# Index projection: part of the adaLN shift-column sums moved from the Vector engine to TensorE, with new column space in the column PSUM bank

A Trainium2 kernel in raw Bass, reviewed for correctness before it was run.

## The reference

~~~python
import math
import jax, jax.numpy as jnp
from jax import lax
import numpy as np
D_MODEL = 1024
BATCH = 1
SEQ = 2048
DEPTH = 1
CHUNK = 64
Q_BLOCK = 128
A_HEADS = 4
A_DH = D_MODEL // 16
B_HEADS = 8
B_DH = D_MODEL // 16
IDX_HEADS = 16
IDX_DH = 64
TOPK_MAX = 256
D_FF = 4 * D_MODEL
EPS = 1e-6
D_MIX = A_HEADS * 2 * A_DH + B_HEADS * B_DH
IN_SIZES = (A_HEADS * 2 * A_DH, A_HEADS * 2 * A_DH, A_HEADS * 2 * A_DH,
            B_HEADS * B_DH, B_DH, B_DH,
            IDX_HEADS * IDX_DH, IDX_DH, IDX_HEADS)
N_IN = sum(IN_SIZES)
kernel_name = "hybrid_diffattn_dsa_adaln_block"
def rmsnorm(x, g):
    xf = x.astype(jnp.float32)
    y = xf * lax.rsqrt(jnp.mean(xf * xf, axis=-1, keepdims=True) + EPS)
    return y.astype(x.dtype) * g
def alibi_slopes(n):
    return jnp.asarray(2.0 ** (-8.0 * np.arange(1, n + 1, dtype=np.float32) / n), dtype=jnp.float32)
def chunk_allowed(q_pos, k_pos):
    return k_pos[None, :] < (q_pos[:, None] // CHUNK + 1) * CHUNK
def split_columns(proj):
    offsets = []
    acc = 0
    for size in IN_SIZES[:-1]:
        acc += size
        offsets.append(acc)
    return jnp.split(proj, offsets, axis=-1)
def diff_attention_block(q1, q2, k1, k2, v, lam, lam_init, subln_g, q_pos, slopes):
    L = k1.shape[1]
    k_pos = jnp.arange(L, dtype=jnp.int32)
    dist = jnp.abs(q_pos[:, None] - k_pos[None, :]).astype(jnp.float32)
    bias = jnp.where(chunk_allowed(q_pos, k_pos)[None],
                     -slopes[:, None, None] * dist[None], -jnp.inf)
    scale = A_DH ** -0.5
    s1 = jnp.einsum('bqhd,bkhd->bhqk', q1, k1).astype(jnp.float32) * scale + bias
    s2 = jnp.einsum('bqhd,bkhd->bhqk', q2, k2).astype(jnp.float32) * scale + bias
    attn = jax.nn.softmax(s1, axis=-1) - lam.astype(jnp.float32) * jax.nn.softmax(s2, axis=-1)
    o = jnp.einsum('bhqk,bkhv->bqhv', attn.astype(v.dtype), v)
    o = rmsnorm(o, subln_g) * (1.0 - lam_init)
    return o.reshape(o.shape[0], o.shape[1], -1)
def dsa_block(q, k, v, q_idx, k_idx, w_idx, q_pos, slopes, topk):
    L = k.shape[1]
    k_pos = jnp.arange(L, dtype=jnp.int32)
    rel = jax.nn.relu(jnp.einsum('bqhd,bkd->bqhk', q_idx, k_idx))
    score = jnp.einsum('bqh,bqhk->bqk', w_idx, rel).astype(jnp.float32)
    score = jnp.where(chunk_allowed(q_pos, k_pos)[None], score, -jnp.inf)
    kk = min(topk, L)
    top_val, top_idx = lax.top_k(score, kk)
    valid = top_val > -jnp.inf
    k_sel = jax.vmap(lambda kb, ib: kb[ib])(k, top_idx)
    v_sel = jax.vmap(lambda vb, ib: vb[ib])(v, top_idx)
    logits = jnp.einsum('bqhd,bqkd->bhqk', q, k_sel).astype(jnp.float32) * (B_DH ** -0.5)
    dist = jnp.abs(q_pos[None, :, None] - top_idx).astype(jnp.float32)
    logits = logits - slopes[None, :, None, None] * dist[:, None]
    logits = jnp.where(valid[:, None], logits, -jnp.inf)
    p = jax.nn.softmax(logits, axis=-1)
    o = jnp.einsum('bhqk,bqkd->bqhd', p.astype(v_sel.dtype), v_sel)
    return o.reshape(o.shape[0], o.shape[1], -1)
def setup_inputs(seed: int = 0) -> dict:
    key = jax.random.key(seed)
    ks = jax.random.split(key, 16)
    nrm = jax.random.normal
    f32 = jnp.float32
    return {
        "x": nrm(ks[0], (BATCH, SEQ, D_MODEL), f32),
        "c": nrm(ks[1], (BATCH, D_MODEL), f32),
        "norm1_g": 1.0 + 0.02 * nrm(ks[2], (DEPTH, D_MODEL), f32),
        "norm2_g": 1.0 + 0.02 * nrm(ks[3], (DEPTH, D_MODEL), f32),
        "w_ada": nrm(ks[4], (DEPTH, D_MODEL, 6 * D_MODEL), f32) * D_MODEL ** -0.5,
        "b_ada": 0.02 * nrm(ks[5], (DEPTH, 6 * D_MODEL), f32),
        "w_in": nrm(ks[6], (DEPTH, D_MODEL, N_IN), f32) * D_MODEL ** -0.5,
        "lam_q1": 0.1 * nrm(ks[7], (DEPTH, A_DH), f32),
        "lam_k1": 0.1 * nrm(ks[8], (DEPTH, A_DH), f32),
        "lam_q2": 0.1 * nrm(ks[9], (DEPTH, A_DH), f32),
        "lam_k2": 0.1 * nrm(ks[10], (DEPTH, A_DH), f32),
        "subln_g": 1.0 + 0.02 * nrm(ks[11], (DEPTH, 2 * A_DH), f32),
        "w_out": nrm(ks[12], (DEPTH, D_MIX, D_MODEL), f32) * D_MIX ** -0.5,
        "w_ff1": nrm(ks[13], (DEPTH, D_MODEL, D_FF), f32) * D_MODEL ** -0.5,
        "w_ff2": nrm(ks[14], (DEPTH, D_FF, D_MODEL), f32) * D_FF ** -0.5,
        "final_g": 1.0 + 0.02 * nrm(ks[15], (D_MODEL,), f32),
    }
def reference(x, c, norm1_g, norm2_g, w_ada, b_ada, w_in, lam_q1, lam_k1, lam_q2, lam_k2,
              subln_g, w_out, w_ff1, w_ff2, final_g):
    B, S, _ = x.shape
    topk = min(TOPK_MAX, S // 4)
    slopes_a = alibi_slopes(A_HEADS)
    slopes_b = alibi_slopes(B_HEADS)
    pos = jnp.arange(S, dtype=jnp.int32)
    cond = jax.nn.silu(c)
    for l in range(DEPTH):
        lam_init = 0.8 - 0.6 * math.exp(-0.3 * l)
        mod = jnp.einsum('bd,de->be', cond, w_ada[l]) + b_ada[l]
        sh1, sc1, g1, sh2, sc2, g2 = [m[:, None, :] for m in jnp.split(mod, 6, axis=-1)]
        h = rmsnorm(x, norm1_g[l]) * (1.0 + sc1) + sh1
        proj = jnp.einsum('bsd,de->bse', h, w_in[l])
        aq, ak, av, bq, bk, bv, iq, ik, iw = split_columns(proj)
        aq = aq.reshape(B, S, A_HEADS, 2, A_DH)
        ak = ak.reshape(B, S, A_HEADS, 2, A_DH)
        av = av.reshape(B, S, A_HEADS, 2 * A_DH)
        bq = bq.reshape(B, S, B_HEADS, B_DH)
        iq = iq.reshape(B, S, IDX_HEADS, IDX_DH)
        iw = iw * (IDX_HEADS * IDX_DH) ** -0.5
        lam = (jnp.exp(jnp.sum(lam_q1[l] * lam_k1[l])) - jnp.exp(jnp.sum(lam_q2[l] * lam_k2[l]))
               + lam_init)
        blocks = []
        for i in range(S // Q_BLOCK):
            q0, q_end = i * Q_BLOCK, (i + 1) * Q_BLOCK
            q_pos = pos[q0:q_end]
            oa = diff_attention_block(aq[:, q0:q_end, :, 0], aq[:, q0:q_end, :, 1],
                                      ak[:, :q_end, :, 0], ak[:, :q_end, :, 1], av[:, :q_end],
                                      lam, lam_init, subln_g[l], q_pos, slopes_a)
            ob = dsa_block(bq[:, q0:q_end], bk[:, :q_end], bv[:, :q_end],
                           iq[:, q0:q_end], ik[:, :q_end], iw[:, q0:q_end],
                           q_pos, slopes_b, topk)
            blocks.append(jnp.concatenate([oa, ob], axis=-1))
        mix = jnp.concatenate(blocks, axis=1)
        x = x + g1 * jnp.einsum('bsm,md->bsd', mix, w_out[l])
        h2 = rmsnorm(x, norm2_g[l]) * (1.0 + sc2) + sh2
        ff = jnp.einsum('bsf,fd->bsd',
                        jnp.square(jax.nn.relu(jnp.einsum('bsd,df->bsf', h2, w_ff1[l]))), w_ff2[l])
        x = x + g2 * ff
    return rmsnorm(x, final_g)
_drawn_inputs = setup_inputs
def setup_inputs(seed=0):
    import zlib
    import numpy as np
    out = dict(_drawn_inputs(seed))
    spreads = {}
    factors = {'norm2_g': 10.555,
     'lam_q1': 37.576,
     'lam_k1': 59.432,
     'lam_q2': 33.307,
     'lam_k2': 53.107,
     'subln_g': 7.725,
     'final_g': 7.947}
    for name, (base, spread) in spreads.items():
        noise = np.random.default_rng([zlib.crc32(name.encode()), seed]).standard_normal(out[name].shape)
        drawn = base * np.exp(spread * noise) if base else spread * noise
        out[name] = __import__('jax').numpy.asarray(drawn.astype(out[name].dtype))
    for name, factor in factors.items():
        out[name] = (out[name] * factor).astype(out[name].dtype)
    return out
~~~

## The kernel before

This version passed the check below.

Parts that the change does not touch are left out, as marked.

~~~python
import math
from contextlib import ExitStack
import concourse.bass as bass
from concourse import mybir
F32 = mybir.dt.float32
F32R = mybir.dt.float32r
I32 = mybir.dt.int32
U8 = mybir.dt.uint8
I8 = mybir.dt.int8
ALU = mybir.AluOpType
ACT = mybir.ActivationFunctionType
AX = mybir.AxisListType
P = 128
SEQ = 2048
DM = 1024
KT = DM // P
FF = 4 * DM
NB = SEQ // P
GT = 512
NG = SEQ // GT
DH = 64
A_HEADS, B_HEADS, I_HEADS = 4, 8, 16
N_IN = 3280
CT = (N_IN + P - 1) // P
LAST_COLS = N_IN - (CT - 1) * P
R_AQ, R_AK, R_AV, R_BQ, R_BK, R_BV, R_IQ, R_IK, R_IW = 0, 512, 1024, 1536, 2048, 2112, 2176, 3200, 3264
TOPK = min(256, SEQ // 4)
EPS = 1e-6
LAM_INIT = 0.8 - 0.6 * math.exp(0.0)
BIG = 1e30
SLOPE_A = [2.0 ** (-8.0 * (h + 1) / A_HEADS) for h in range(A_HEADS)]
SLOPE_B = [2.0 ** (-8.0 * (h + 1) / B_HEADS) for h in range(B_HEADS)]
IW_SCALE = (I_HEADS * DH) ** -0.5
TOPK_ROUNDS = 24
SHIFT_EXP = -12.0 * math.log(2.0)
SCH = 1024
QU = 3
TR = 3
PT = 3
INDEX_SLACK = 0.0636
REST_FROM, REST_PACE, ROUNDS, INDEX_MASK = 132.07, 8.185, -26.461, 168.05
INDEX_PLACES = dict(index=-10.95, relu=-518.06, add=-25.25, chain0=-91.79, chain1=-87.39, keep=-319.67, split=239.2,
                    lo=191.27, mm=29.75, evac=-79.21, evac_lo=-185.88, store=-387.22, kept_mask=-566.03,
                    weights=-221.42, vload=-82.91, ahead=56.8, vturn=-270.56, vcopy=-9.75)
ATT_SLACK = 0.1614
SCORES_AHEAD = 0.22
PLACES = dict(score=0.03, read=-3.29, exp=66.07, combine=-2.58, turn=-0.11, turned=-79.89, pv=0.26, out=-108.45,
              back=-88.77, backed=66.65, bias=38.40, search=-35.69, fetch=-21.49, keep=31.52, store=-45.68,
              chosen=29.67)
SEARCHES, ROUND = {12: 218.07, 13: 629.63, 14: 200.49, 15: 228.54}, -2.25
MASK_AT, MASK_STEP = 6.84, -26.95
INDEX_TILES = [17, 18, 19, CT - 1, 20, 21, 22, 23, 24]
assert sorted(INDEX_TILES) == list(range(R_IQ // P, CT))
SPLIT = 12
def bc(ap, n=P):
    return ap.partition_broadcast(n)
class Scratch:
    def __init__(self, nc):
        def t(name, shape):
            return nc.dram_tensor("dram_" + name, shape, F32, kind="Internal").ap()
# ... lines 61 to 65 left out
        self.masks = nc.dram_tensor("dram_masks", [NB, P, SEQ], U8, kind="Internal").ap()
# ... lines 67 to 71 left out
KEY_TILES = [*range(R_AK // P, R_AK // P + 4), R_BK // P, CT - 1]
# ... lines 73 to 82 left out
class Keep:
    def __init__(self, nc, ctx):
        def sb(name, shape, dt=F32):
            return ctx.enter_context(nc.sbuf_tensor(name, shape, dt))
# ... lines 87 to 99 left out
class Early:
    def __init__(self, nc, over):
        def sb(name, shape, dt=F32):
            return over.enter_context(nc.sbuf_tensor("early_" + name, shape, dt))
# ... lines 104 to 107 left out
        self.second = sb("second", [P, SEQ])
        self.queries = sb("queries", [P, QU, 2, 2, 2, P], F32R)
        self.diagonal = sb("diagonal", [P, GT])
        self.low = sb("low", [P, GT])
        self.ka = sb("ka", [P, 2 * A_HEADS, SEQ], F32R)
        self.rank = sb("rank", [P, SEQ])
        self.rank_kept = None
        self.ranks_kept = 0
def index_projection(nc, keep, scr, x, w_in, ht_hi, ht_lo, xt_first, ada_first, lamt, w_early, rest, c, norm1_g, norm2_g, w_ada, b_ada,
                     lam_q1, lam_k1, lam_q2, lam_k2):
    EC = 6 * DM // GT
    FIRST_CHUNKS = (2, 3, 0, 1)
    CHUNKS = FIRST_CHUNKS + tuple(range(4, EC))
    KH = KT // 2
    B_SH1, B_SC1, B_G1, B_SH2, B_SC2, B_G2 = range(0, 6 * KT, KT)
    VEC, TURNED = 64, 256
    ada_view = w_ada[0].rearrange("(p k) e -> p k e", k=KT)
    w_view = w_in[0].rearrange("(k p) e -> p k e", p=P)
    x_view = x[0].rearrange("(g t p) d -> g p t d", p=P, t=GT // P)
    TG = GT // P
    EV = 2
    WS = 3
    PB = 3
    EARLY = 3
    ADA_FROM = EARLY * NG - 2
    NI = len(INDEX_TILES)
    def stored_by(n):
        return sum(16 * stores_of(INDEX_TILES[order[m][0]]) for m in range(n % EV, n, EV))
    order = [(i, g) for g in range(NG) for i in range(EARLY)]
    order += [(i, g) for i in range(EARLY, NI) for g in range(NG)]
    through = [1 + max(n for n, (i, _) in enumerate(order) if i == tile) for tile in range(NI)]
    with ExitStack() as ctx:
        def sb(name, shape, dt=F32):
            return ctx.enter_context(nc.sbuf_tensor(name, shape, dt))
        def sem(name):
            return ctx.enter_context(nc.semaphore(name))
        xt_second = sb("xt", [P, TG, DM])
        ada = sb("ada_w", [P, 2, KH, GT])
        acc = sb("ada_sums", [P, 2, GT])
        vec = sb("ada_vectors", [P, P])
        vcol = sb("ada_vector_cols", [P, P])
        mcol = sb("ada_cols", [P, KT])
        gcol = sb("gate_cols", [P, P])
        grow = sb("gate_rows", [2 * KT, P])
        ccol = sb("ccol", [P, KT])
        ecol = sb("ecol", [P, KT])
        cond = sb("cond", [P, KT])
        ones = sb("ones", [P, 2])
        lamj = sb("lamj", [P, DH])
# ... lines 157 to 166 left out
        tps = ctx.enter_context(nc.psum_tensor("tps", [P, 4, GT], F32))
        ps = ctx.enter_context(nc.psum_tensor("ps", [P, PB, GT], F32))
        cps = ctx.enter_context(nc.psum_tensor("col_psum", [P, GT], F32))
# ... lines 170 to 185 left out
        s_ehi = sem("s_evac_hi")
        s_elo = sem("s_evac_lo")
        s_st = [sem(f"s_stored{n}") for n in range(EV)]
        s_sc = sem("s_scales")
        s_c = sem("s_c_in")
        s_lin = sem("s_lam_in")
        s_vec = sem("s_vectors_in")
        s_exp = sem("s_c_exp")
        s_lam = sem("s_lam")
        s_id = sem("s_ident")
        s_ones = sem("s_ones")
        s_ada = [[sem(f"s_ada{at}_in{n}") for n in range(2)] for at in range(len(FIRST_CHUNKS))]
        s_rest = [sem(f"s_ada_rest_in{n}") for n in range(2)]
        s_acc = sem("s_ada_summed")
        s_col = sem("s_ada_cols")
        s_vt = sem("s_vectors_turned")
        s_v = sem("s_dve_step")
        s_cols = sem("s_norm1_cols")
        s_gc = sem("s_gate_cols")
        s_gt = sem("s_gates_turned")
        s_gr = sem("s_gate_rows")
        s_gate = sem("s_gate_out")
        s_rw = sem("s_rest_first_in")
        s_rwh = sem("s_rest_first_hi")
        def xt(g):
            return xt_second if g % 2 else xt_first
        def ada_in(at, h):
            if at in (1, 2, 3):
                return ada_first[:, at - 1, h * KH:(h + 1) * KH, :]
            return ada[:, h]
        def junk(g):
# ... lines 217 to 224 left out
        with nc.Block(no_gpsimd_drain=True) as block:
            @block.gpsimd
            def _(pool):
# ... lines 228 to 233 left out
                def load_ada(at):
                    for h in range(2):
                        pool.wait_ge(s_acc, KT * (at - 1) + KH * (h + 1))
                        e = CHUNKS[at]
                        pool.dma_start(ada[:, h], ada_view[:, h * KH:(h + 1) * KH, e * GT:(e + 1) * GT]).then_inc(s_rest[h], 16)
                nc.gpsimd.memset(keep.ident[:], 0.0).then_inc(s_id, 1)
                pool.wait_ge(s_id, 1)
# ... lines 241 to 265 left out
            def _(sp):
                sp.dma_start(ccol[:], c.rearrange("o (p k) -> p (o k)", k=KT)).then_inc(s_c, 16)
                for at, e in enumerate(FIRST_CHUNKS):
                    if at == 2:
                        sp.dma_start(xt(0)[:], x_view[0]).then_inc(s_x[0], 16)
                    for h in range(2):
                        sp.dma_start(ada_in(at, h), ada_view[:, h * KH:(h + 1) * KH, e * GT:(e + 1) * GT]
                                     ).then_inc(s_ada[at][h], 16)
                for i in (1, 2):
                    tile = INDEX_TILES[i]
# ... lines 276 to 287 left out
            def _(act):
# ... lines 289 to 306 left out
                def squares(g, tiles):
                    act.wait_ge(s_x[g % 2], 16 * (g // 2 + 1))
                    if g == 1:
                        act.wait_ge(s_acc, 2 * KT)
                    for t in tiles:
                        if g or t:
# ... lines 313 to 350 left out
                for g in range(1, NG):
                    evac(EARLY * (g - 1))
                    first_parts(g, range(0, KH))
                    if g + 1 < NG:
                        squares(g + 1, range(0, 2))
                    evac(EARLY * g - 2)
                    first_parts(g, range(KH, KT))
                    if g + 1 < NG:
                        squares(g + 1, range(2, TG))
# ... lines 360 to 371 left out
            def _(dve):
# ... lines 373 to 382 left out
                    if ada_after(n) is not None:
                        for h in range(2):
                            ada_sums(ada_after(n), h)
                step = [0]
                def then(ins):
                    step[0] += 1
                    ins.then_inc(s_v, 1)
                    dve.wait_ge(s_v, step[0])
                def ada_sums(at, h, between=None):
                    if at < 4:
                        dve.wait_ge(s_ada[at][h], 16)
                    else:
                        dve.wait_ge(s_rest[h], 16 * (at - 3))
                    if h == 0 and at >= 2:
                        dve.wait_ge(s_col, at - 1)
                    for k in range(h * KH, (h + 1) * KH):
                        if between and k == (h + 1) * KH - 2:
                            between()
                        if k == 0:
                            ins = nc.vector.tensor_scalar(acc[:, at % 2, :], ada_in(at, h)[:, k % KH, :], cond[:, k:k + 1], None,
                                                          ALU.mult)
                        else:
                            dve.wait_ge(s_acc, KT * at + k)
                            ins = nc.vector.scalar_tensor_tensor(out=acc[:, at % 2, :], in0=ada_in(at, h)[:, k % KH, :],
                                                                 scalar=cond[:, k:k + 1], in1=acc[:, at % 2, :],
                                                                 op0=ALU.mult, op1=ALU.add)
                        ins.then_inc(s_acc, 1)
                def sums_of(block, dst):
                    return nc.vector.tensor_tensor(dst, cps[:, block:block + KT], vcol[:, block:block + KT], ALU.add)
                def norm_cols(n, scale_block, shift_block, done):
                    dve.wait_ge(s_col, done)
                    then(sums_of(scale_block, mcol[:]))
                    nc.vector.scalar_tensor_tensor(out=keep.cols[:, 2 * n, :], in0=mcol[:], scalar=1.0,
                                                   in1=vcol[:, (6 + n) * KT:(7 + n) * KT], op0=ALU.add, op1=ALU.mult)
                    return sums_of(shift_block, keep.cols[:, 2 * n + 1, :])
                nc.vector.memset(ones[:], 1.0).then_inc(s_ones, 1)
                nc.vector.memset(vec[DH:P, :], 0.0).then_inc(s_ones, 1)
                nc.vector.memset(gcol[:], 0.0).then_inc(s_ones, 1)
                nc.vector.memset(scale[0:DH], 1.0).then_inc(s_sc, 1)
                nc.vector.memset(scale[DH:P], IW_SCALE).then_inc(s_sc, 1)
                dve.wait_ge(s_exp, 1)
                then(nc.vector.tensor_scalar(ecol[:], ecol[:], 1.0, None, ALU.add))
                then(nc.vector.reciprocal(ecol[:], ecol[:]))
                then(nc.vector.tensor_tensor(cond[:], ccol[:], ecol[:], ALU.mult))
                def lambdas():
                    dve.wait_ge(s_lin, 64)
# ... lines 429 to 448 left out
                def activations(g):
                    for k in range(KT + 1):
                        n = g * KT + k
                        if g == 0 and k == 1:
                            split_w(0)
                        if k == KH:
                            if g:
                                evac(EARLY * g - 2)
# ... lines 457 to 469 left out
                ada_sums(0, 0)
                dve.wait_ge(s_vt, 1)
                nc.vector.tensor_copy(vcol[:], cps[:, VEC:VEC + P])
                ada_sums(0, 1)
                lambdas()
                for h in range(2):
                    ada_sums(1, h)
                dve.wait_ge(s_exp, 2)
                nc.vector.scalar_tensor_tensor(out=keep.neg_lam[:], in0=lams[:, 3:4], scalar=-LAM_INIT,
                                               in1=lams[:, 2:3], op0=ALU.add, op1=ALU.subtract)
                ada_sums(2, 0)
                variance(0)
                ada_sums(2, 1, lambda: inverse(0))
                for h in range(2):
                    ada_sums(3, h)
                norm_cols(0, B_SC1, B_SH1, 4).then_inc(s_cols, 1)
                dve.wait_ge(s_cols, 1)
                activations(0)
                split_w(2)
                norms(1)
                for g in range(1, NG):
                    evac(EARLY * (g - 1))
                    activations(g)
                    if g + 1 < NG:
                        norms(g + 1)
                    evac(EARLY * g - 1)
                split_w(EARLY)
                dve.wait_ge(s_sc, 2)
                for n in range(EARLY * NG - EARLY, len(order)):
                    evac(n)
                    i, g = order[n]
                    if i >= EARLY and g == 0 and i + 1 < NI:
                        split_w(i + 1)
                    if n == len(order) - 3:
# ... lines 504 to 508 left out
                        dve.wait_ge(s_gt, 1)
                        nc.vector.tensor_copy(grow[:], cps[0:2 * KT, TURNED:TURNED + P]).then_inc(s_gr, 1)
            @block.tensor
            def _(pe):
                def unit(n, i, g):
# ... lines 514 to 516 left out
                    for k in range(KT):
                        if i == 0:
                            pe.wait_ge(s_hl, KT * g + k + 1)
                        for a, b in ((w_hi, ht_hi), (w_hi, ht_lo), (w_lo, ht_hi)):
                            mm = nc.tensor.matmul(ps[:, n % PB, :], a[:, i % WS, k, :], b[:, g, k, :],
                                                  start=(m == 0), stop=(m == 3 * KT - 1))
                            m += 1
                    mm.then_inc(s_mm, 1)
                def turn(g, part, halves=(0, 1)):
                    pe.wait_ge(s_xn, TG * (g + 1))
                    first = part * KT // 2
                    for k in range(first + halves[0] * KT // 4, first + (halves[-1] + 1) * KT // 4):
                        n = g * KT + k
                        if n >= 4:
                            pe.wait_ge(s_uo if k % 2 else s_ue, (n - 4) // 2 + 1)
                        for t in range(TG):
                            tr = nc.tensor.transpose(tps[:, k % 4, t * P:(t + 1) * P],
                                                     xt(g)[:, t, k * P:(k + 1) * P], keep.ident[:])
                        tr.then_inc(s_tp, 1)
                def columns(at):
                    pe.wait_ge(s_acc, KT * (at + 1))
                    for j in range(GT // P):
                        col = CHUNKS[at] * (GT // P) + j
                        mm = nc.tensor.matmul(cps[:, col:col + 1], acc[:, at % 2, j * P:(j + 1) * P], ones[:, 0:1],
                                              start=True, stop=True)
                    mm.then_inc(s_col, 1)
                pe.wait_ge(s_id, 2)
                pe.wait_ge(s_vec, 48)
                pe.wait_ge(s_ones, 3)
                nc.tensor.matmul(cps[:, VEC:VEC + P], vec[:], keep.ident[:], start=True, stop=True).then_inc(s_vt, 1)
                for at in range(3):
                    columns(at)
                turn(0, 0, (0,))
                columns(3)
                turn(0, 0, (1,))
                turn(0, 1)
                for n, (i, g) in enumerate(order):
                    if ada_after(n - 3) is not None:
                        columns(ada_after(n - 3))
                    if n == len(order) - 1:
                        pe.wait_ge(s_gc, 1)
                        nc.tensor.matmul(cps[:, TURNED:TURNED + P], gcol[:], keep.ident[:], start=True,
                                         stop=True).then_inc(s_gt, 1)
                    if i < EARLY:
                        if g == 0:
                            pe.wait_ge(s_wlo, i + 1)
                        unit(n, i, g)
                        part = i - 1 if g == 0 else i
                        if g + 1 < NG and part in (0, 1):
# ... lines 566 to 570 left out
REST_TILES = list(range(INDEX_TILES[0]))
FULL_TILES = range(R_AV // P, R_AV // P + 4)
IQU = 3
EARLY_KEYS, EARLY_UNITS = 7, 3
FIRST_LOADS = 10.0
class Engines:
    SEEN = dict(PE=0.055, ACT=0.037, DVE=0.035, Q=0.1)
    WINDOW, RISES, FALLS = 3.413, 0.87, 0.42
# ... lines 579 to 586 left out
    def run(self, job, begin):
        cost = job.cost
        if job.engine == "PE":
# ... lines 590 to 598 left out
            self.before = job
            while begin >= self.window + self.WINDOW:
                self.close_window()
            if self.half:
                cost *= 2
            at, end = begin, begin + cost
            while end > self.window + self.WINDOW:
                self.used += self.window + self.WINDOW - max(at, self.window)
                self.close_window()
# ... lines 608 to 620 left out
def indexing_streams():
    streams = dict(index=[], relu=[], add=[], chain0=[], chain1=[], keep=[], split=[], lo=[], mm=[], evac=[], evac_lo=[],
                   store=[], kept_mask=[], weights=[], vload=[], ahead=[], vturn=[], vcopy=[])
    def put(stream, job):
# ... lines 625 to 629 left out
    for k, b in enumerate(range(2, NB)):
# ... lines 631 to 652 left out
        if b >= SPLIT:
            freed.append(put("keep", Step("keep", "Q", 0.55, 4.0, k + 1, [(add, 0.0)], block=b, k=k, n=n)))
            continue
        chain = f"chain{k % 2}"
        more = dict(block=b, k=k)
# ... lines 658 to 679 left out
    for i, tile in enumerate(REST_TILES):
        weights = []
        if i:
            after = [(loaded, 0.0)] + ([(units[4 * (i - 1) - 1], 0.0)] if i >= 2 else [])
            split = put("split", Step("split", "ACT", 0.946, 0.12, REST_FROM + REST_PACE * (i - 1.5), after, tile=tile, n=i))
            lows.append(put("lo", Step("lo", "DVE", 1.135, 0.09, REST_FROM + REST_PACE * (i - 1.5), [(split, 0.0)],
                                       tile=tile, n=i)))
            weights = [(lows[-1], 0.0)]
# ... lines 688 to 719 left out
def indexing_plan():
# ... lines 721 to 723 left out
    def ready(job):
# ... lines 725 to 731 left out
        return t
    while True:
        best = None
        for name, jobs in streams.items():
            if at[name] == len(jobs):
                continue
            job = jobs[at[name]]
            t = ready(job)
            if t is None:
                continue
            begin = max(t, engines.clock[job.engine])
            order = (int(begin / INDEX_SLACK), job.key)
# ... lines 744 to 759 left out
def indexing(nc, keep, scr, w_in, ht_hi, ht_lo, rest, before, early):
# ... lines 761 to 770 left out
    with ExitStack() as ctx:
        def sb(name, shape, dt=F32):
            return ctx.enter_context(nc.sbuf_tensor(name, shape, dt))
        def sem(name):
            return ctx.enter_context(nc.semaphore(name))
# ... lines 776 to 796 left out
        sps = ctx.enter_context(nc.psum_tensor("isps", [P, 2, SCH], F32))
        ps = ctx.enter_context(nc.psum_tensor("r_ps", [P, 4, GT], F32))
# ... lines 799 to 804 left out
        s_relu = sem("s_relu2")
        s_acc = sem("s_index_summed")
        s_thr = [sem(f"s_threshold{n}") for n in range(2)]
        s_cnt = [sem(f"s_counted{n}") for n in range(2)]
        s_mask = sem("s_masked")
        s_mst = [sem(f"s_mask_stored{n}") for n in range(2)]
        s_kept = [sem(f"s_rank_kept{n}") for n in range(3)]
        s_v = sem("s_dve_chain2")
        s_w = sem("s_rest_w_in")
        s_whi = sem("s_rest_w_hi")
# ... lines 815 to 826 left out
        TK_NT, TK_N, TK_G, TK_R, TK_LO, TK_HI, TK_NEED, TK_T = range(8)
# ... lines 828 to 830 left out
        with nc.Block(no_gpsimd_drain=True) as block:
# ... lines 832 to 850 left out
            def _(pool):
# ... lines 852 to 904 left out
                for job in plan:
# ... lines 906 to 921 left out
                    elif job.kind == "keep":
                        pool.wait_ge(s_acc, job.n)
                        length = P * (job.block + 1)
                        pool.dma_start(scr.ranks[job.block - SPLIT, :, 0:length],
# ... lines 926 to 942 left out
                early.rank_kept, early.ranks_kept = s_kept[(NB - 3) % 3], kept[(NB - 3) % 3]
            @block.tensor
            def _(pe):
                def turn_iw():
                    pe.wait_ge(s_iwt, 32)
                    for part in range(2):
                        for n in range(NB - 2):
                            at = part * GT + n * I_HEADS
                            tr = nc.tensor.transpose(sps[:, 1, at:at + I_HEADS], iw_rows[part][:, n * P:(n + 1) * P],
                                                     keep.ident[0:I_HEADS, 0:I_HEADS])
                    tr.then_inc(s_iwp, 1)
                seen = -1
                for job in plan:
                    if job.kind == "score":
# ... lines 957 to 966 left out
                        for a in range(0, job.width, GT):
                            b = min(a + GT, job.width)
                            for part in range(2):
                                mm = nc.tensor.matmul(sps[:, job.n % 2, a:b], iq[:, job.unit % IQU, part, job.head % 2, :],
                                                      ki[:, job.c * SCH + a:job.c * SCH + b],
                                                      start=part == 0, stop=part == 1)
                        mm.then_inc(s_qk, 1)
                    elif job.kind == "mm":
# ... lines 975 to 984 left out
                        for m, (a, b) in enumerate(((w_hi, ht_hi), (w_hi, ht_lo), (w_lo, ht_hi))):
                            mm = nc.tensor.matmul(ps[:, job.n % 4, :], a[:, i % 2, job.part, :], b[:, job.g, job.part, :],
                                                  start=job.part == 0 and m == 0, stop=job.part == KT - 1 and m == 2,
                                                  skip_group_check=True)
# ... lines 989 to 1017 left out
            def _(act):
# ... lines 1019 to 1022 left out
                for job in plan:
                    if job.kind == "relu":
                        act.wait_ge(s_qk, job.n + 1)
                        if job.n >= 2:
                            act.wait_ge(s_acc, job.n - 1)
                        nc.scalar.activation(spare[:, job.n % 2, 0:job.width], sps[:, job.n % 2, 0:job.width],
                                             ACT.Relu).then_inc(s_relu, 1)
# ... lines 1030 to 1062 left out
            def _(dve):
                step = [0]
                def mark(ins):
                    step[0] += 1
                    ins.then_inc(s_v, 1)
                    return step[0]
                def then(ins):
                    dve.wait_ge(s_v, mark(ins))
                before.wait(dve)
                nc.vector.memset(scale[:], 1.0).then_inc(s_sc, 1)
# ... lines 1073 to 1095 left out
                for job in plan:
# ... lines 1097 to 1101 left out
                    if job.kind == "add":
# ... lines 1103 to 1108 left out
                        if job.head == 0:
                            if job.block - 3 >= SPLIT:
                                dve.wait_ge(s_kept[job.k % 3], 16 * ((job.block - 3 - SPLIT) // 3 + 1))
                            nc.vector.tensor_scalar(dst, got, w, None, ALU.mult).then_inc(s_acc, 1)
                        else:
                            dve.wait_ge(s_acc, job.n - job.chunks + 1)
                            nc.vector.scalar_tensor_tensor(out=dst, in0=got, scalar=w, in1=dst,
                                                           op0=ALU.mult, op1=ALU.add).then_inc(s_acc, 1)
                    elif job.kind == "start":
                        dve.wait_ge(s_acc, job.n)
                        searched[q] = mark(nc.vector.tensor_reduce(col(TK_R), row, AX.X, ALU.max, apply_absolute_value=True))
                    elif job.kind == "steps":
                        dve.wait_ge(s_v, searched[q])
                        then(nc.vector.tensor_scalar(col(TK_R).bitcast(I32), col(TK_R).bitcast(I32), 0x7F800000, None,
                                                     ALU.bitwise_and))
# ... lines 1124 to 1143 left out
                    elif job.kind == "mask":
# ... lines 1145 to 1154 left out
                        elif job.part == 1:
                            dve.wait_ge(s_v, searched[q])
                            if job.k:
                                dve.wait_ge(s_mask, job.k)
# ... lines 1159 to 1161 left out
                        elif job.part == 2:
                            dve.wait_ge(s_v, searched[q])
                            searched[q] = mark(nc.vector.tensor_tensor_scan(out=row, data0=tied, data1=tied, initial=0.0,
                                                                            op0=ALU.add, op1=ALU.max))
                        elif job.part == 3:
                            dve.wait_ge(s_v, searched[q])
                            searched[q] = mark(nc.vector.scalar_tensor_tensor(out=tied, in0=row, scalar=col(TK_NEED), in1=tied,
                                                                              op0=ALU.is_le, op1=ALU.mult))
                        else:
                            dve.wait_ge(s_v, searched[q])
                            nc.vector.tensor_tensor(under, under, tied, ALU.subtract).then_inc(s_mask, 1)
                    elif job.kind == "lo":
# ... lines 1174 to 1183 left out
SETS = FF // 2 // P
WOPS = 8
RING = 4
def output_mlp(nc, keep, scr, late, block, done, x, subln_g, w_out, w_ff1, w_ff2, final_g, out):
    FIRST, LAST = -2, NB + 1
    LOOP, LOOP_END = 4, NB - 8
    HALF = SEQ // 2
    HF = FF // 2
    D2 = DM // 2
    KH = KT // 2
    NS = 2 * SETS
    PER = NS // 2
    PAIRS = HF // (2 * P)
    STAGES = (P_A11, P_S1, P_S2, P_A12, P_S3, P_S4, P_A22)
    NT = HALF // P
    B_X, B_Z, B_Y, B_W = range(4)
# ... lines 1200 to 1215 left out
    LOWS = ((P_A11, P_S2, P_S1, P_S3, P_A12, P_S4, P_A22), (P_S1, P_A11, P_S2, P_S3, P_A12, P_S4, P_A22))
    SUMS = {P_S1: 1, P_S3: 2, P_S2: 3, P_S4: 4}
    ON_ACT = (0, 1, PER - 2, PER - 1, PER, PER + 1)
    w1_view = w_ff1[0].rearrange("(k p) f -> p k f", p=P)
    with ExitStack() as ctx:
        def sb(name, shape, dt=F32):
            return ctx.enter_context(nc.sbuf_tensor(name, shape, dt))
        def sem(name):
            return late.enter_context(nc.semaphore(name))
        with ExitStack() as one:
            def sb1(name, shape, dt=F32):
                return one.enter_context(nc.sbuf_tensor(name, shape, dt))
# ... lines 1228 to 1235 left out
        with ExitStack() as two:
            def sb2(name, shape, dt=F32):
                return two.enter_context(nc.sbuf_tensor(name, shape, dt))
# ... lines 1239 to 1251 left out
        with ExitStack() as zero:
            def sb0(name, shape, dt=F32):
                return zero.enter_context(nc.sbuf_tensor(name, shape, dt))
# ... lines 1255 to 1273 left out
        with ExitStack() as copied:
            copied.enter_context(nc.sbuf_tensor("before_s4", [P, 4 * DM + DM + 4 * DM + 8 * DM + 20 * DM], F32))
            s2_copy = copied.enter_context(nc.sbuf_tensor("s2_copy", [P, 4, KH, P], F32))
        with ExitStack() as banks:
            ps = banks.enter_context(nc.psum_tensor("m_ps", [P, 8, GT], F32))
        mps = ctx.enter_context(nc.psum_tensor("mps", [P, DM], F32))
        ops = ctx.enter_context(nc.psum_tensor("ops", [P, 2, DM], F32))
        hps = ctx.enter_context(nc.psum_tensor("hps", [P, DM], F32))
# ... lines 1282 to 1776 left out
        def _(dve):
# ... lines 1778 to 1893 left out
            def w1_sums12(n):
# ... lines 1895 to 1898 left out
                if n:
                    dve.wait_ge(c_wl, made[n - 1, 3])
                nc.vector.tensor_tensor(tt[:, 0], raw[:, 0:KH, 1], raw[:, 0:KH, 0], ALU.subtract).then_inc(c_wt, 1)
                dve.wait_ge(c_wt, 4 * n + 1)
                nc.vector.tensor_tensor(tt[:, 1], raw[:, KH:KT, 1], tt[:, 0], ALU.subtract).then_inc(c_wt, 1)
            def w1_sum3(n):
                if n >= NS:
                    return
                raw = wr[:, n % 2]
                nc.vector.tensor_tensor(raw[:, 0:KH, 1], raw[:, KH:KT, 1], raw[:, 0:KH, 1], ALU.subtract).then_inc(c_wt, 1)
            def w1_sum4(n):
                raw = wr[:, n % 2]
                dve.wait_ge(c_wt, 4 * n + 2)
                dve.wait_ge(c_wl, made[n, 0])
                nc.vector.tensor_tensor(raw[:, 0:KH, 0], raw[:, KH:KT, 0], tt[:, 1], ALU.subtract).then_inc(c_wt, 1)
            def w1_low(n, j):
                if n >= NS:
# ... lines 1916 to 2205 left out
        def _(pe):
            def turn_mix(t, other):
# ... lines 2208 to 2213 left out
                tr.then_inc(s_mt, 1)
            def products(t, slot, half, between=None):
                n = 0
                for k in range(KT):
# ... lines 2218 to 2340 left out
MIX_BEFORE = (1, 1, 4, 2, 2, 2)
MASK_PARTS = 5
# ... lines 2343 to 2581 left out
def attention(nc, keep, scr, late, block, early, spent):
# ... lines 2583 to 2585 left out
    with ExitStack() as ctx:
        def sb(name, shape, dt=F32):
            return ctx.enter_context(nc.sbuf_tensor(name, shape, dt))
        def sem(name):
            return late.enter_context(nc.semaphore(name))
# ... lines 2591 to 2612 left out
        sps = ctx.enter_context(nc.psum_tensor("sps", [P, 2, SCH], F32))
        tps = ctx.enter_context(nc.psum_tensor("tps2", [P, TR, GT], F32))
        ops = ctx.enter_context(nc.psum_tensor("ops2", [P, 2 * P], F32))
# ... lines 2616 to 2639 left out
        TK_NT, TK_N, TK_G, TK_R, TK_LO, TK_HI, TK_NEED, TK_T = range(8)
# ... lines 2641 to 2847 left out
        def _(dve):
            step = [0]
            def mark(ins):
                step[0] += 1
                ins.then_inc(s_v, 1)
                return step[0]
            def then(ins):
                dve.wait_ge(s_v, mark(ins))
            then(nc.vector.tensor_tensor(table[:, SEQ - P:SEQ], table[:, SEQ - P:SEQ], early.diagonal[:, P:2 * P],
                                         ALU.min))
# ... lines 2858 to 2869 left out
            for job in plan:
# ... lines 2871 to 2878 left out
                elif job.kind == "steps":
                    n = job.length
                    dve.wait_ge(s_v, searched)
                    then(nc.vector.tensor_scalar(col(TK_R).bitcast(I32), col(TK_R).bitcast(I32), 0x7F800000, None,
                                                 ALU.bitwise_and))
# ... lines 2884 to 2903 left out
                elif job.kind == "mask":
# ... lines 2905 to 2917 left out
                    elif job.part == 1:
                        dve.wait_ge(s_v, searched)
                        nc.vector.tensor_scalar(col(TK_NEED), col(TK_N), float(TOPK - n), None, ALU.add)
                        searched = mark(nc.vector.scalar_tensor_tensor(out=tied, in0=row, scalar=col(TK_LO), in1=under,
                                                                       op0=ALU.is_ge, op1=ALU.mult))
                    elif job.part == 2:
                        dve.wait_ge(s_v, searched)
                        searched = mark(nc.vector.tensor_tensor_scan(out=row, data0=tied, data1=tied, initial=0.0,
                                                                     op0=ALU.add, op1=ALU.max))
                    elif job.part == 3:
                        dve.wait_ge(s_v, searched)
                        searched = mark(nc.vector.scalar_tensor_tensor(out=tied, in0=row, scalar=col(TK_NEED), in1=tied,
                                                                       op0=ALU.is_le, op1=ALU.mult))
                    else:
                        dve.wait_ge(s_v, searched)
                        nc.vector.tensor_tensor(under, under, tied, ALU.subtract).then_inc(s_mask, 1)
                elif job.kind == "bias":
# ... lines 2935 to 3002 left out
def hybrid_block(nc, x, c, norm1_g, norm2_g, w_ada, b_ada, w_in, lam_q1, lam_k1, lam_q2, lam_k2,
                 subln_g, w_out, w_ff1, w_ff2, final_g, out):
    scr = Scratch(nc)
    with ExitStack() as ctx:
        keep = Keep(nc, ctx)
        first = nc.free_semaphores[0]
        with ExitStack() as over:
            over.enter_context(nc.sbuf_tensor("first_high_group", [P, KT, GT], F32))
            w_early = over.enter_context(nc.sbuf_tensor("w_early", [P, 2, KT, P], F32))
            over.enter_context(nc.sbuf_tensor("before_last_group", [P, 2 * KT * GT - 2 * KT * P - 4 * DH], F32))
            lamt = over.enter_context(nc.sbuf_tensor("lamt", [P, 4, DH], F32))
            xt_first = over.enter_context(nc.sbuf_tensor("xt_first", [P, GT // P, DM], F32))
            over.enter_context(nc.sbuf_tensor("first_low_group", [P, KT, GT], F32))
            ada_first = over.enter_context(nc.sbuf_tensor("ada_first", [P, 3, KT, GT], F32))
        with ExitStack() as over:
            early = Early(nc, over)
        with ExitStack() as inner:
            ht_hi = inner.enter_context(nc.sbuf_tensor("ht_hi", [P, NG, KT, GT], F32R))
            ht_lo = inner.enter_context(nc.sbuf_tensor("ht_lo", [P, NG, KT, GT], F32R))
            with ExitStack() as over:
                rest = Rest(over.enter_context(nc.sbuf_tensor("r_w_raw", [P, KT, P], F32)),
                            over.enter_context(nc.sbuf_tensor("r_w_hi", [P, 2, KT, P], F32R)),
                            over.enter_context(nc.sbuf_tensor("r_w_lo", [P, 2, KT, P], F32R)))
# ... lines 3026 to 3032 left out
_INS = ["x", "c", "norm1_g", "norm2_g", "w_ada", "b_ada", "w_in", "lam_q1", "lam_k1", "lam_q2", "lam_k2",
        "subln_g", "w_out", "w_ff1", "w_ff2", "final_g"]
def kernel(**inputs):
# ... lines 3036 to 3040 left out
    for name in _INS:
        a = np.ascontiguousarray(inputs[name])
        arrays[f"in_{name}"] = a
        args.append(nc.dram_tensor(f"in_{name}", a.shape, mybir.dt.from_np(a.dtype), kind="ExternalInput").ap())
    args.append(nc.dram_tensor("out_0", (1, SEQ, DM), F32, kind="ExternalOutput").ap())
# ... lines 3046 to 3049 left out
~~~

## The change

The first four modulation chunks gate the first normalised activations, and their weighted sums over eight row slices run one after another on the Vector engine. For the two shift chunks, slices 3, 6 and 7 are now multiplied directly on TensorE, with the weight slice stationary and the matching column of `cond` moving. The products accumulate into eight spare columns of `cps`. The Vector engine skips those slices, keeps the `s_acc` numbering by larger increments, and adds the partial columns to the bias columns before the norm columns are formed.

~~~diff
--- before.py
+++ after.py
@@ -119,9 +119,10 @@
     FIRST_CHUNKS = (2, 3, 0, 1)
     CHUNKS = FIRST_CHUNKS + tuple(range(4, EC))
     KH = KT // 2
     B_SH1, B_SC1, B_G1, B_SH2, B_SC2, B_G2 = range(0, 6 * KT, KT)
-    VEC, TURNED = 64, 256
+    VEC, TURNED, PART = 64, 256, 384
+    BY_PRODUCTS = (3, 6, 7)
     ada_view = w_ada[0].rearrange("(p k) e -> p k e", k=KT)
     w_view = w_in[0].rearrange("(k p) e -> p k e", p=P)
     x_view = x[0].rearrange("(g t p) d -> g p t d", p=P, t=GT // P)
     TG = GT // P
@@ -197,8 +198,9 @@
         s_ada = [[sem(f"s_ada{at}_in{n}") for n in range(2)] for at in range(len(FIRST_CHUNKS))]
         s_rest = [sem(f"s_ada_rest_in{n}") for n in range(2)]
         s_acc = sem("s_ada_summed")
         s_col = sem("s_ada_cols")
+        s_part = sem("s_ada_part_cols")
         s_vt = sem("s_vectors_turned")
         s_v = sem("s_dve_step")
         s_cols = sem("s_norm1_cols")
         s_gc = sem("s_gate_cols")
@@ -394,10 +396,13 @@
                     else:
                         dve.wait_ge(s_rest[h], 16 * (at - 3))
                     if h == 0 and at >= 2:
                         dve.wait_ge(s_col, at - 1)
+                    split = 2 <= at < 4
                     for k in range(h * KH, (h + 1) * KH):
-                        if between and k == (h + 1) * KH - 2:
+                        if split and k in BY_PRODUCTS:
+                            continue
+                        if between and k == KH + 1:
                             between()
                         if k == 0:
                             ins = nc.vector.tensor_scalar(acc[:, at % 2, :], ada_in(at, h)[:, k % KH, :], cond[:, k:k + 1], None,
                                                           ALU.mult)
@@ -405,9 +410,12 @@
                             dve.wait_ge(s_acc, KT * at + k)
                             ins = nc.vector.scalar_tensor_tensor(out=acc[:, at % 2, :], in0=ada_in(at, h)[:, k % KH, :],
                                                                  scalar=cond[:, k:k + 1], in1=acc[:, at % 2, :],
                                                                  op0=ALU.mult, op1=ALU.add)
-                        ins.then_inc(s_acc, 1)
+                        after = k + 1
+                        while split and after in BY_PRODUCTS:
+                            after += 1
+                        ins.then_inc(s_acc, after - k)
                 def sums_of(block, dst):
                     return nc.vector.tensor_tensor(dst, cps[:, block:block + KT], vcol[:, block:block + KT], ALU.add)
                 def norm_cols(n, scale_block, shift_block, done):
                     dve.wait_ge(s_col, done)
@@ -481,8 +489,11 @@
                 variance(0)
                 ada_sums(2, 1, lambda: inverse(0))
                 for h in range(2):
                     ada_sums(3, h)
+                dve.wait_ge(s_part, 2)
+                then(nc.vector.tensor_tensor(vcol[:, B_SH1:B_SH1 + KT], cps[:, PART:PART + KT], vcol[:, B_SH1:B_SH1 + KT],
+                                             ALU.add))
                 norm_cols(0, B_SC1, B_SH1, 4).then_inc(s_cols, 1)
                 dve.wait_ge(s_cols, 1)
                 activations(0)
                 split_w(2)
@@ -539,16 +550,29 @@
                         col = CHUNKS[at] * (GT // P) + j
                         mm = nc.tensor.matmul(cps[:, col:col + 1], acc[:, at % 2, j * P:(j + 1) * P], ones[:, 0:1],
                                               start=True, stop=True)
                     mm.then_inc(s_col, 1)
+                def part_columns(at):
+                    pe.wait_ge(s_v, 3)
+                    for h in range(2):
+                        pe.wait_ge(s_ada[at][h], 16)
+                    for j in range(GT // P):
+                        col = PART + CHUNKS[at] * (GT // P) + j
+                        for k in BY_PRODUCTS:
+                            mm = nc.tensor.matmul(cps[:, col:col + 1], ada_in(at, k // KH)[:, k % KH, j * P:(j + 1) * P],
+                                                  cond[:, k:k + 1], start=k == BY_PRODUCTS[0], stop=k == BY_PRODUCTS[-1])
+                    mm.then_inc(s_part, 1)
                 pe.wait_ge(s_id, 2)
                 pe.wait_ge(s_vec, 48)
                 pe.wait_ge(s_ones, 3)
                 nc.tensor.matmul(cps[:, VEC:VEC + P], vec[:], keep.ident[:], start=True, stop=True).then_inc(s_vt, 1)
                 for at in range(3):
+                    if at == 2:
+                        part_columns(at)
                     columns(at)
+                part_columns(3)
+                columns(3)
                 turn(0, 0, (0,))
-                columns(3)
                 turn(0, 0, (1,))
                 turn(0, 1)
                 for n, (i, g) in enumerate(order):
                     if ada_after(n - 3) is not None:
~~~

## The check

The check is the build for the chip, then a run in the instruction-level simulator with its race detector on. The run must end, and the outputs must be finite and agree with the reference within bounds. The ways it can end:

A. it passes
B. a data race: two accesses to the same memory (SBUF, PSUM or DRAM) that nothing orders, a PSUM bank conflict among them
C. a semaphore race: a wait that different increments can meet, or an increment or clear that is not ordered with a wait and can change what the wait sees
D. deadlock or hang: instructions wait on each other for ever, whether the build finds the cycle, the simulator stops, or the run times out
E. NaN or inf turns up in an output or on the way
F. wrong values: finite, but they differ from the reference by more than the check allows
G. a read of memory that was never written or still holds another tile's data, or an access out of bounds
H. the build refuses the kernel: no space, an operand or instruction that the hardware rules do not allow, or a check of the builder such as low-precision accumulation
I. the chip stops the program with an error

## The review, before the run

**Least trusted place: the bank behind `cps`.** `cps` is `[P, GT]` fp32, exactly one 2 KiB bank on 128 partitions. It holds the ada columns 0–47, `VEC` 64–191, `TURNED` 256–383 and now `PART` 384–391. PE writes it and DVE reads it.

The old code kept the two engines apart:
- The `vcol` copy waits for `s_vt`. The next PE write, `columns(0)`, waits for `s_acc` 8, which DVE reaches only after the copy.
- `norm_cols` waits for `s_col` 4. PE's next `columns(4)` waits for `s_acc` 40, which comes after those reads in DVE order.

The new read is `cps[:, PART:PART + KT]` after `dve.wait_ge(s_part, 2)`. That wait orders it after `part_columns(3)` only. PE then runs `columns(3)`, which waits for `s_acc` 32. DVE supplies 32 with its last `ada_sums(3, 1)` instruction, just before the read.

The wait for `s_col` 4 sits inside `norm_cols`, one statement later. So nothing orders the read of columns 384–391 against the four matmuls writing columns 4–7 of the same bank and partitions.

Both timings meet:
- If PE is late, `s_part` reaches 2 with `s_acc` already 32. PE goes straight into `columns(3)` while DVE wakes.
- If DVE is late, its last sum releases `columns(3)` and the read together.

The bytes are disjoint, but the Trainium skill's PSUM page says a TensorE write against a VectorE access in one bank and quadrant collides whatever the address. Waiting for `s_col` 4 before this read would close it.

**`s_acc` counts.** At chunk 2 the base is 16. Slices 0 and 1 give 17 and 18, slice 2 adds 2 to make 20, slice 4 gives 21, and slice 5 adds 3 to make 24. The waits `KT * at + k` are 17, 18, 20 and 21, all met exactly. Chunk 3 runs 24 to 32 the same way. `load_ada(4)` wants 28 and 32, and the ACT wait of `2 * KT` is unchanged. Increments of 2 and 3 on compute instructions are unusual and leave a small build risk.

**`cond`.** `pe.wait_ge(s_v, 3)` is the third `then`, the multiply that writes `cond`. It is not rewritten in the code shown.

**Weight buffers.** Chunks 2 and 3 lie in `ada_first[:, 1]` and `[:, 2]`, each half with its own semaphore at 16. Those bytes later become `ht_lo` groups 2 and 3. DVE waits for `s_part` 2 before `activations(0)`. Later ACT work depends on PE work or columns that follow `part_columns`. Safe.

**`acc` reuse.** Chunks 2 and 3 still wait for `s_col` 1 and 2. Safe.

**Deadlock.** `part_columns` waits only for DMAs and `s_v`. Moving `columns(3)` ahead of the first `turn` is harmless, since DVE reaches `s_acc` 32 without any turned tile. The callback now fires at `k == KH + 1`, slice 5, which is not skipped.

**Accumulation.** Each column's three matmuls are consecutive, with start at slice 3 and stop at slice 7. A later start clears bits, not data, and nothing accumulates across groups.

**Arithmetic and shapes.** The product contracts over partitions as the ones-matmul did. `CHUNKS[2]` is 0 and `CHUNKS[3]` is 1, so the columns are 384–391, matching `B_SH1`. In-place `vcol[:, 0:8]` goes through `then`, so `sums_of` reads the new value. Each slice counts once. All of `PART` is written before it is read. The instruction has one PSUM input.

Chances: A 0.27, B 0.60, C 0.03, D 0.02, E 0.01, F 0.02, G 0.01, H 0.03, I 0.01.

Forecast: B.

## The result

The version failed with a data race.

~~~text
PsumBankConflict: PSUM bank conflict (core 0): DVE READ(col_psum) and the earlier PE WRITE(col_psum) both use PSUM bank 7, partitions 0-31, and nothing orders them: the earlier instruction is PE instruction #41 and engine DVE is only synchronized with PE instructions through #37. Two engines may not access one 2048-byte PSUM bank within the same 32-partition quadrant at the same time, reads included and whether or not their bytes overlap (here partitions 0-127 on PE and 0-127 on DVE): the bank is one single-ported RAM per partition and the hardware does not arbitrate. On trn2 the NEFF runs to completion and NRT reports TRAINIUM_NC_ERROR_TYPE_PSUM_COLLISION (NRT_EXEC_COMPLETED_WITH_ERR, code 1004), a colliding read can return corrupted data and a colliding Activation or DVE write is mostly dropped; measured for every pairing of a PE write, an Activation read or write and a DVE read or write in one block, clean across quadrants and across banks. Order the two with a semaphore wait, or put them on different banks. (neuron-cc's scheduler fences such pairs, in a pass concourse does not run; Tile serializes the accesses to each PSUM bank.)
Prior Instruction I-1087 :  PE Matmult out=[dt.float32@col_psum_set+7:[[512, 128], [1, 1]]] in=[dt.float32@ones_set:[[2, 128], [1, 1]], dt.float32@ada_sums_set+896:[[1024, 128], [1, 128]]] start_tensor_calc=True stop_tensor_calc=True tile_size=(128, 128) tile_position=(0, 0)  update:S[s_ada_cols]++1
Current Instruction I-625 : DVE TensorTensor wait:S[s_ada_part_cols]>=2 out=[dt.float32@ada_vector_cols_set:[[128, 128], [1, 8]]] in=[dt.float32@col_psum_set+384:[[512, 128], [1, 8]], dt.float32@ada_vector_cols_set:[[128, 128], [1, 8]]] op=AluOpType.add  update:S[s_dve_step]++1
~~~

## The repair

A later version passed the same check. Against the failing version:

~~~diff
--- before.py
+++ after.py
@@ -485,19 +485,19 @@
                 dve.wait_ge(s_exp, 2)
                 nc.vector.scalar_tensor_tensor(out=keep.neg_lam[:], in0=lams[:, 3:4], scalar=-LAM_INIT,
                                                in1=lams[:, 2:3], op0=ALU.add, op1=ALU.subtract)
                 ada_sums(2, 0)
                 variance(0)
                 ada_sums(2, 1, lambda: inverse(0))
                 for h in range(2):
                     ada_sums(3, h)
                 dve.wait_ge(s_part, 2)
-                then(nc.vector.tensor_tensor(vcol[:, B_SH1:B_SH1 + KT], cps[:, PART:PART + KT], vcol[:, B_SH1:B_SH1 + KT],
+                then(nc.vector.tensor_tensor(vcol[:, B_SH1:B_SH1 + KT], ps[:, PB - 1, PART:PART + KT], vcol[:, B_SH1:B_SH1 + KT],
                                              ALU.add))
                 norm_cols(0, B_SC1, B_SH1, 4).then_inc(s_cols, 1)
                 dve.wait_ge(s_cols, 1)
                 activations(0)
                 split_w(2)
                 norms(1)
                 for g in range(1, NG):
                     evac(EARLY * (g - 1))
                     activations(g)
@@ -552,19 +552,19 @@
                                               start=True, stop=True)
                     mm.then_inc(s_col, 1)
                 def part_columns(at):
                     pe.wait_ge(s_v, 3)
                     for h in range(2):
                         pe.wait_ge(s_ada[at][h], 16)
                     for j in range(GT // P):
                         col = PART + CHUNKS[at] * (GT // P) + j
                         for k in BY_PRODUCTS:
-                            mm = nc.tensor.matmul(cps[:, col:col + 1], ada_in(at, k // KH)[:, k % KH, j * P:(j + 1) * P],
+                            mm = nc.tensor.matmul(ps[:, PB - 1, col:col + 1], ada_in(at, k // KH)[:, k % KH, j * P:(j + 1) * P],
                                                   cond[:, k:k + 1], start=k == BY_PRODUCTS[0], stop=k == BY_PRODUCTS[-1])
                     mm.then_inc(s_part, 1)
                 pe.wait_ge(s_id, 2)
                 pe.wait_ge(s_vec, 48)
                 pe.wait_ge(s_ones, 3)
                 nc.tensor.matmul(cps[:, VEC:VEC + P], vec[:], keep.ident[:], start=True, stop=True).then_inc(s_vt, 1)
                 for at in range(3):
                     if at == 2:
                         part_columns(at)
~~~

## Which parts matter

Each of these was run through the same check:

- only the part of the repair at lines 494 to 494 (from `then(nc.vector.tensor_tensor(vcol[:, B_SH1:B_SH1 + KT], cps[:, PART:PA`) of the failing version: read memory that it had not written, or went out of bounds ("RuntimeError: Attempt to read data for psum tensor ps (id: 2) accessed memory that's uninitialized")
- only the part of the repair at lines 561 to 561 (from `mm = nc.tensor.matmul(cps[:, col:col + 1], ada_in(at, k // KH)[:, k % `) of the failing version: read memory that it had not written, or went out of bounds ("RuntimeError: Attempt to read data for psum tensor col_psum (id: 3) accessed memory that's uninitialized")

## Why

**The fault.** `cps` is one PSUM bank, `[P, GT]` fp32; the tool calls it bank 7. The change gives it a further use as the target of `part_columns` and adds a Vector read before the ones in `norm_cols`. That read is `cps[:, PART:PART + KT]`, guarded only by `dve.wait_ge(s_part, 2)`.

TensorE runs `part_columns(3)` and then `columns(3)`, and nothing between them waits for the new read. `s_part` reaches 2 on the last matmul of `part_columns(3)`. `columns(3)` waits for `s_acc` at `KT * (at + 1)`, which is 32. The Vector engine supplies that with its last sum, immediately before the new read. So the read and the four matmuls of `columns(3)` are both free to run.

**The count in the message.** Matmuls on TensorE, in code order:

| Step | Matmuls | Running total |
|---|---|---|
| vector turn | 1 | 1 |
| `columns(0)` | 4 | 5 |
| `columns(1)` | 4 | 9 |
| `part_columns(2)` | 4 × 3 = 12 | 21 |
| `columns(2)` | 4 | 25 |
| `part_columns(3)` | 12 | 37 |
| `columns(3)` | 4 | 41 |

The message says the Vector engine is "only synchronized with PE instructions through #37", the end of `part_columns(3)`. The conflicting write is #41, the last matmul of `columns(3)`. Its operands agree:
- Output column 7 is 4 · `CHUNKS[3]` + 3.
- Input offset 896 is 512 for `at % 2 == 1` plus 3 · 128.
- It updates `s_ada_cols`, the semaphore `s_col`.

The read waits for `s_ada_part_cols` and takes `col_psum+384`. The bytes do not overlap; the bank and the partitions do.

The earlier version was safe here because the read of these sums was in `norm_cols`, behind `dve.wait_ge(s_col, done)` with 4. The new read sits one statement ahead of that wait.

**The repair.** Both changed lines move the partial columns from `cps` to `ps[:, PB - 1, ...]`, bank 2 of the three in `ps`. The new read and `columns(3)` then use different banks, so they may overlap. This removes the conflict itself; it does not hide it from the check.

`s_part` still orders the read after its producers. The reads of `cps` in `norm_cols(0, B_SC1, B_SH1, 4)` are still behind `s_col` 4. The first ordinary use of that `ps` bank is `unit` at `n == 2`. In TensorE order it follows `unit` at `n == 0`, which waits for `s_hl`. The lines that raise `s_hl` are left out, but the repaired version passed the race detector.

The part runs show that the two lines form one move. With only the read moved, it reads `ps` columns nobody has written. With only the matmuls moved, it reads `cps` columns nobody has written. Both runs ended in an uninitialised read.

**Not involved.** The repaired version keeps these unchanged:
- the larger `s_acc` increments
- the skipped slices
- the changed callback position
- `columns(3)` ahead of the first `turn`

Putting `columns(3)` back after that `turn` would add no wait on the read, so it is unlikely to be a cure (not run).

A smaller repair would put `dve.wait_ge(s_col, 4)` before the new read (not run). The Vector engine waits for that value in the next statement anyway.

The message does not settle how far the two instructions overlapped in simulated time. It says only that nothing ordered them.

## On a chip

It could do harm on a chip: the Trainium skill's page "PSUM — Partial Sum Buffer" says a TensorE write and a VectorE access in one bank and quadrant at the same time are not arbitrated, end the run with status 1004 and mostly give the reader wrong data, even at disjoint columns. Wrong values could then enter the norm shift columns. No chip run is shown, and whether these short matmuls would really overlap the read is not settled.

## The review in hindsight

The review was right, in letter and in place. The deciding step was to treat `cps` as one bank and ask what TensorE may be doing there when each Vector read runs. It stated "That wait orders it after `part_columns(3)` only" and found that the last sum both precedes the read and releases `columns(3)`. The tool's #37 and #41 are exactly that gap.

Its remark that the columns are disjoint but the bank is not kept it from closing the question on addresses. Its cure, waiting for `s_col` 4 first, is consistent with the evidence but was not run; the repair shown separates the banks instead.

The small build risk it left for increments of 2 and 3 did not materialise. The failing version reached the simulator with them, and the repaired version kept them and passed.

## What to carry to other kernels

When new results are placed in free columns of a PSUM bank already in use, check every cross-engine pair on that bank and quadrant, not only pairs that share bytes. A semaphore on the producing matmul does not order the reader against what TensorE issues after that matmul; look at what comes next there and whether the reader itself has just released it. One way out is to give the new results another bank: move the writes and the reads together, and check the pairs on that bank in the same way.
